# A change to a kernel

A Trainium2 kernel in raw Bass. Each change is traced through the code before it is run; then its result is given, and at the end why.

## The inputs

From the reference program:

~~~python
D_MODEL = 1024
BATCH = 1
SEQ = 512
DEPTH = 2
CHUNK = 64
MEM_LEN = 256
EPS = 1e-6
NEG_INF = -1e30
A_Q_HEADS = 8
A_KV_HEADS = 2
A_HEAD_DIM = 64
A_WINDOW = 128
A_WIN_CHUNKS = A_WINDOW // CHUNK
A_WIDTH = A_Q_HEADS * A_HEAD_DIM
B_HEADS = 4
B_KEY_DIM = 128
B_VAL_DIM = 128
B_WIDTH = B_HEADS * B_VAL_DIM
ROT_BASE = 10000.0
C_WIDTH = D_MODEL
C_CONV = 3
X_HEADS = 4
X_HEAD_DIM = D_MODEL // X_HEADS
EVEN_SPLITS = (A_WIDTH,
               A_KV_HEADS * A_HEAD_DIM,
               A_KV_HEADS * A_HEAD_DIM,
               A_WIDTH,
               B_HEADS * B_KEY_DIM,
               B_HEADS * B_KEY_DIM,
               B_WIDTH,
               B_WIDTH)
EVEN_IN = sum(EVEN_SPLITS)
EVEN_SPLIT_POINTS = tuple(int(p) for p in np.cumsum(EVEN_SPLITS)[:-1])
MIX_WIDTH = A_WIDTH + B_WIDTH
ODD_IN = 4 * C_WIDTH
N_EVEN = (DEPTH + 1) // 2
N_ODD = DEPTH // 2
DEPTH_2 = 1
POOL_WINDOWS = (2, 4, 8, 16)
POOL_GROUPS = 4
POOL_GROUP_DIM = D_MODEL // 8
MLA_HEADS = 8
def setup_inputs(seed=0):
    out = dict(first_inputs(seed))
    for name, value in second_inputs(seed + 1).items():
        if name != "x":
            out[name + "_2"] = value
    return out
def setup_inputs(seed=0):
    import zlib
    import numpy as np
    out = dict(_drawn_inputs(seed))
    spreads = {}
    factors = {'e_norm': 3.01,
     'e_sink': 64.0,
     'o_norm': 2.917,
     'o_conv_b': 3.846,
     'c_norm': 8.0,
     'c_mem_norm': 8.0,
     'gate_b_2': 6.28,
     'q_norm_g_2': 5.214,
     'kv_norm_g_2': 5.827,
     'mem_norm_g_2': 8.0,
     'b_router_group_2': 64.0,
     'b_router_expert_2': 31.384,
     'pool_scale_2': 8.0,
     'ffn_norm_g_2': 4.813}
    for name, (base, spread) in spreads.items():
        noise = np.random.default_rng([zlib.crc32(name.encode()), seed]).standard_normal(out[name].shape)
        drawn = base * np.exp(spread * noise) if base else spread * noise
        out[name] = __import__('jax').numpy.asarray(drawn.astype(out[name].dtype))
    for name, factor in factors.items():
        out[name] = (out[name] * factor).astype(out[name].dtype)
    return out
~~~

## The kernel

This version passes the check below. Parts that the changes do not touch are left out, as marked.

~~~python
from contextlib import ExitStack
import numpy as np
import concourse.bass as bass
from concourse import mybir
F32 = mybir.dt.float32
F32R = mybir.dt.float32r
I32 = mybir.dt.int32
ALU = mybir.AluOpType
ACT = mybir.ActivationFunctionType
AX = mybir.AxisListType
P = 128
T = 512
TT = T // P
D = 1024
KT = D // P
MEM = 256
MT = MEM // P
EPS = 1e-6
NEG = -1e30
BLOCKS = 8
RING = 3
# ... lines 22 to 27 stand in the diff
                  ("conv_w0", 8), ("conv_w1", 8), ("conv_w2", 8), ("conv_b", 8), ("final1", 8), ("mix", 8),
                  ("gate_b0", 8), ("gate_b1", 8), ("gate_b2", 8), ("q_norm", 3), ("kv_norm", 2),
                  ("pool_scale", 4), ("m2_norm", 8), ("ffn", 8), ("final2", 8), ("sink", 8), ("inv2", 1), ("sign2", 1)):
    VECTORS[_name] = (_at, _n)
    _at += _n
N_VECTORS = _at
STREAM = [
    ("e_aq", 4, 4, "each"), ("e_ak", 1, 1, "each"), ("e_bq", 4, 4, "each"), ("e_bk", 4, 4, "each"),
    ("e_av", 1, 1, "each"), ("e_bv", 4, 4, "last"),
    ("e_ag", 4, 4, "each"), ("e_bg", 4, 4, "each"), ("e_out", 8, 8, "each"),
    ("k0", 8, 8, "each"), ("v0a", 4, 2, "last"), ("v0b", 4, 2, "last"), ("q0", 8, 8, "each"),
    ("o0", 8, 8, "each"),
    ("conv", 32, 32, "each"), ("o_out", 8, 8, "each"),
    ("k1", 8, 8, "each"), ("v1a", 4, 2, "last"), ("v1b", 4, 2, "last"), ("q1", 8, 8, "each"),
    ("o1", 8, 8, "each"),
    ("qd", 3, 3, "each"), ("kvd", 2, 2, "each"), ("kr", 2, 2, "each"),
    ("uv0", 1, 4, "each"), ("uk0", 1, 4, "each"), ("uq0", 3, 8, "last"),
    ("uv1", 1, 4, "each"), ("uk1", 1, 4, "each"), ("uq1", 3, 8, "last"),
    ("br_mla", 16, 16, "each"),
    ("pool", 4, 4, "each"), ("pool_w", 1, 4, "each"), ("g_pool", 12, 16, "each"),
    ("k2", 4, 4, "each"), ("v2", 4, 2, "last"), ("xq", 4, 4, "each"), ("g_mem", 12, 16, "each"),
# ... lines 49 to 61 left out
        else:
            _used += 1
            RELEASE.append(("used", _used))
    _u += _n
    _a += _accs
# ... lines 67 to 73 stand in the diff
            return ctx.enter_context(nc.sbuf_tensor(name, shape, dt))
        def sem(name):
            return ctx.enter_context(nc.semaphore(name))
        w_ring = sb("w_ring", [P, RING, D])
        hi_ring = sb("hi_ring", [P, RING, D], F32R)
        lo_ring = sb("lo_ring", [P, RING, D], F32R)
        X = sb("X", [P, KT, T])
        xa_hi = sb("xa_hi", [P, KT, T], F32R)
        xa_lo = sb("xa_lo", [P, KT, T], F32R)
        yb_hi = sb("yb_hi", [P, KT, T], F32R)
# ... lines 84 to 86 left out
        U = sb("U", [P, KT, T])
        arena = sb("arena", [P, 11264])
        sumsq = sb("sumsq", [P, T])
        RB = sb("RB", [P, T])
        RBm = sb("RBm", [P, MEM])
        sq = sb("sq", [P, 2, T])
        ident = sb("ident", [P, P])
        ones = sb("ones", [P, P])
# ... lines 95 to 108 left out
        G = ps("G", [P, BANKS, T])
        S = ps("S", [P, 2, T])
        TR = ps("TR", [P, T])
        O = ps("O", [P, T])
        def V(name, j):
            return vec[:, VECTORS[name][0] + j:VECTORS[name][0] + j + 1]
        def A(lo, *shape):
            n = int(np.prod(shape))
            v = arena[:, lo:lo + n]
            if len(shape) == 2:
                v = v.rearrange("p (a b) -> p a b", a=shape[0])
            return v
# ... lines 121 to 126 left out
        low = sem("unit_low")
# ... lines 128 to 151 left out
        dve_order = sem("dve_order")
# ... lines 153 to 166 left out
        rope_f = sem("rope_arg")
        rope_s = sem("rope_sine")
        rt_land = sem("router_landed")
        h2_ready = sem("h2_ready")
        rt_full = sem("router_full")
# ... lines 172 to 188 stand in the diff
                 ("c1", KT, T, 1), ("f1", KT, T, 0), ("mix", KT, T, 1), ("qd", 3, T, 1), ("kvd", 2, T, 1),
                 ("m2", KT, MEM, 1), ("ffn", KT, T, 0), ("f2", KT, T, 0)]
        NB = {}
        tiles = splits = 0
        for i, (name, n, w, split) in enumerate(NORMS):
            NB[name] = (i, tiles, splits, n, w, split)
# ... lines 195 to 228 left out
        xk, xv = A(0, KT, MEM), A(2048, 2, D)
        xP, xPT = A(4096, 2, T), [A(5120, 4, T), A(7168, 4, T)]
        c_gb, c_gc, c_u, c_z, c_cv = A(0, T), A(512, T), A(1024, T), A(1536, T + 2), A(2560, T)
        c_gl, c_gs, c_y32 = A(3072, 2, T), A(4096, 2, T), A(5120, 2, T)
        RBq, RBk = A(0, T), A(512, T)
        krope = A(1024, 2, T)
        cos2, sin2 = A(2048, T), A(2560, T)
        cosq, sinq = A(3072, T), A(3584, T)
        maskc = A(4096, P)
        qrope = A(4992, 2, T)
        vh = A(6016, 4, T)
        mP, mPT = A(8064, 2, T), A(9088, 4, T)
        qn, kn = U[:, 0:4, :], U[:, 4:8, :]
        b_gl, b_gs, b_tmp = A(8064, 2, T), A(9088, 2, T), A(10112, T)
        pu, pa, pb_ = A(0, T + 16), A(528, T + 16), A(1056, T + 16)
        edge = A(1600, 4, 16)
        p_y32 = A(1664, 2, T)
        m2raw, q2 = A(0, KT, MEM), A(0, 4, T)
        k2t, v2t = A(2048, 4, MEM), A(3072, 2, T)
        P2, PT2 = A(4096, 2, T), [A(5120, 4, T), A(5120, 4, T)]
        rw = A(0, KT, 36)
        r_b, r_iota = A(288, 36), A(324, 32)
# ... lines 251 to 264 stand in the diff
            sp.dma_start(vec[:, :], vectors).then_inc(boot, 16)
            sp.dma_start(ident[:, :], ident_in).then_inc(boot, 16)
            sp.dma_start(X[:, :, :], x_in).then_inc(x_land, 16)
            sp.dma_start(cosT, tables[0]).then_inc(boot, 16)
            sp.dma_start(sinT, tables[1]).then_inc(boot, 16)
            sp.dma_start(RBm[:, :], window).then_inc(boot, 16)
            for n in range(RING):
                sp.dma_start(w_ring[:, n, :], stream[n]).then_inc(landed[n], 16)
            with sp.Fori(1, UNITS_PADDED // RING) as r:
                for s in range(RING):
                    sp.wait_ge(low, r * RING + (s + 1 - RING))
                    sp.dma_start(w_ring[:, s, :],
                                 stream[bass.ds(r * RING + s, 1)].rearrange("a p n -> (a p) n")
# ... lines 278 to 308 stand in the diff
            sp.wait_ge(stored, 16 * KT)
        @block.gpsimd
        def _(pool):
            nc.gpsimd.memset(ones[:, :], 1.0).then_inc(consts, 1)
            nc.gpsimd.memset(eps[:, :], EPS).then_inc(consts, 1)
            def lows(first, last):
                with pool.Fori(first // RING, last // RING) as r:
                    for s in range(RING):
                        pool.wait_ge(high, r * RING + (s + 1))
                        nc.gpsimd.tensor_tensor(lo_ring[:, s, :], w_ring[:, s, :], hi_ring[:, s, :],
                                                ALU.subtract).then_inc(low, 1)
            lows(0, UNITS_PADDED)
        @block.scalar
        def _(act):
            act.wait_ge(consts, 2)
            act.wait_ge(boot, 80)
            state = {"high": 0}
            def highs_through(n):
                while state["high"] <= min(n, UNITS_PADDED - 1):
                    m = state["high"]
                    act.wait_ge(landed[m % RING], 16 * (m // RING + 1))
                    if m >= RING:
                        kind, value = RELEASE[m - RING]
                        act.wait_ge(full if kind == "full" else used, value)
                    nc.scalar.activation(hi_ring[:, m % RING, :], w_ring[:, m % RING, :], ACT.Copy).then_inc(high, 1)
# ... lines 334 to 336 left out
            def norm_tile(name, f, src, gain, dst, ready):
                i, base, sbase, n, w, split = NB[name]
                act.wait_ge(*ready)
                if base + f >= 2:
                    act.wait_ge(ssq, base + f - 1)
                if f == 0 and i > 0:
                    act.wait_ge(bc_full, i)
                nc.scalar.activation(sq[:, (base + f) % 2, 0:w], src, ACT.Square).then_inc(xsq, 1)
                if split:
                    nc.scalar.activation(dst, src, ACT.Identity, scale=gain).then_inc(xhi, 1)
            def norm_root(name, width):
                i, _, _, n, w, _ = NB[name]
                act.wait_ge(col_full, i + 1)
                nc.scalar.activation(root[:, 0:w // P], O[:, 0:w // P], ACT.Sqrt, bias=eps[:, :],
                                     scale=1.0 / width).then_inc(col_root, 1)
# ... lines 352 to 363 left out
            def copy_t(u, dst, width, shape=None):
# ... lines 365 to 368 left out
                nc.scalar.activation(dst, src, ACT.Copy).then_inc(pt_ready, 1)
            def high_of(ready, src, dst):
                act.wait_ge(*ready)
                nc.scalar.activation(dst, src, ACT.Copy).then_inc(y_high, 1)
# ... lines 373 to 400 left out
            for h in range(4):
# ... lines 402 to 404 left out
                nc.scalar.activation(sq[:, 0, :], O[:, :], ACT.Square).then_inc(rsq, 1)
# ... lines 406 to 408 left out
                nc.scalar.activation(ret_root, TR[:, :], ACT.Sqrt, bias=eps[:, :], scale=1.0 / P).then_inc(rroot, 1)
                high_of((y_ready, YB["ret"] + h + 1), e_y32[:, h % 2, :], yb_hi[:, 4 + h, :])
            def mem_norm(name, raw, landed_sem, gain):
                for f in range(KT):
                    norm_tile(name, f, raw[:, f, :], V(gain, f), mem_hi[:, f, :], (landed_sem, 16))
# ... lines 414 to 455 left out
            act.dma_start(cosq.bitcast(I32), positions).then_inc(pos_land, 16)
# ... lines 457 to 521 left out
            for u in range(8):
                if u + 1 < 8:
                    one2(u + 1)
                hp, t = divmod(u, TT)
                copy_t(base + u, PT2[0][:, :, t * P:(t + 1) * P], T, True)
                if t == TT - 1:
                    for e in range(2):
                        j = 2 * hp + e
                        high_of((o_full, OB["x2"] + j + 1), O[:, :], yb_hi[:, j, :])
            branch("g_mem", GB["mem"], "gate_b2")
            act.dma_start(rw, router_w).then_inc(rt_land, 16)
            act.dma_start(r_b, router_b).then_inc(rt_land, 16)
            act.dma_start(r_iota, iota_in).then_inc(rt_land, 16)
# ... lines 535 to 555 stand in the diff
            dve.wait_ge(consts, 2)
            dve.wait_ge(boot, 80)
            state = {"n": 0}
            def note(ins):
                ins.then_inc(dve_order, 1)
                state["n"] += 1
            def settle():
                dve.wait_ge(dve_order, state["n"])
            def do(ins):
                note(ins)
                settle()
            def norm_tile(name, f, src, gain, hi, lo):
                i, base, sbase, n, w, split = NB[name]
                if split:
                    dve.wait_ge(xhi, sbase + f + 1)
                    nc.vector.scalar_tensor_tensor(lo, src, gain, hi, ALU.mult, ALU.subtract).then_inc(xlo, 1)
                dve.wait_ge(xsq, base + f + 1)
                if f == 0:
                    if i:
                        dve.wait_ge(col_full, i)
                    nc.vector.tensor_copy(sumsq[:, 0:w], sq[:, (base + f) % 2, 0:w]).then_inc(ssq, 1)
                else:
                    dve.wait_ge(ssq, base + f)
                    nc.vector.tensor_tensor(sumsq[:, 0:w], sumsq[:, 0:w], sq[:, (base + f) % 2, 0:w],
                                            ALU.add).then_inc(ssq, 1)
            def norm_cols(name, dst):
                i, _, _, n, w, _ = NB[name]
# ... lines 583 to 590 left out
            def norm_bc(name, dst):
                i, _, _, n, w, _ = NB[name]
                dve.wait_ge(bc_full, i + 1)
                nc.vector.tensor_copy(dst[:, 0:w], TR[:, 0:w]).then_inc(rb_ready, 1)
# ... lines 595 to 600 left out
            def scaled(a, dst, by, w=T):
                take(a)
                nc.vector.tensor_tensor(dst, G[:, a % BANKS, 0:w], by, ALU.mult).then_inc(evac, 1)
            def by_token(a, dst, col):
                take(a)
                nc.vector.tensor_scalar(dst, G[:, a % BANKS, 0:T], col, None, ALU.mult).then_inc(evac, 1)
            def rotate_pair(a, heads, cos, sin):
# ... lines 608 to 614 left out
                for e in range(2):
                    r = slice(64 * e, 64 * e + 64)
                    note(nc.vector.tensor_tensor(heads[0:64, e, :], rot4[r, 0, :], rot4[r, 1, :], ALU.subtract))
                    ins = nc.vector.tensor_tensor(heads[64:P, e, :], rot4[r, 2, :], rot4[r, 3, :], ALU.add)
# ... lines 619 to 628 left out
            def maxima(u, heads, width, scale, mask=None, mask_at=0, sink=None):
                dve.wait_ge(s_full, u + 1)
                s = S[:, u % 2, 0:heads * width].rearrange("p (h w) -> p h w", h=heads)
                if mask is not None:
                    for h in range(heads):
                        part = S[:, u % 2, h * width + mask_at:(h + 1) * width]
# ... lines 635 to 640 left out
                else:
# ... lines 642 to 644 left out
                    nc.vector.tensor_tensor(snk[:, u % 2, 0:heads], sink, mx[:, u % 2, 0:heads],
                                            ALU.subtract).then_inc(s_max, 1)
                    settle()
            def normalise(u, heads, width, probs, sink=False):
# ... lines 649 to 653 left out
                for h in range(heads):
                    part = probs[:, u % 2, h * width:(h + 1) * width]
# ... lines 656 to 660 left out
            def low_of(src, hi, lo, signal):
                yl["high"] += 1
                dve.wait_ge(y_high, yl["high"])
                nc.vector.tensor_tensor(lo, src, hi, ALU.subtract).then_inc(signal, 1)
# ... lines 665 to 677 left out
            nc.vector.tensor_tensor(ak[64:P, 1, :], G[64:P, a % BANKS, :], RB[64:P, :], ALU.mult).then_inc(evac, 1)
# ... lines 679 to 735 left out
            def residual(stage, norm, gain):
                for f in range(KT):
                    a = ACC0[stage] + f
                    take(a)
                    nc.vector.tensor_tensor(X[:, f, :], X[:, f, :], G[:, a % BANKS, :], ALU.add).then_inc(evac, 1)
# ... lines 741 to 811 left out
            for dst, quarter in ((cos2, 0.25), (sin2, 0.0)):
# ... lines 813 to 819 left out
                nc.vector.tensor_scalar(dst, dst, -float(np.float32(np.pi)), None, ALU.max).then_inc(rope_f, 1)
# ... lines 821 to 842 left out
            for half in range(2):
# ... lines 844 to 851 left out
                for e in range(2):
                    a = ACC0[f"uq{half}"] + 4 + 2 * e
                    take(a + 1)
                    nc.vector.tensor_tensor(sq[:, 0, :], G[:, a % BANKS, :], cosq, ALU.mult).then_inc(evac, 1)
                    do(nc.vector.tensor_tensor(sq[:, 1, :], G[:, (a + 1) % BANKS, :], sinq, ALU.mult))
                    dve.wait_ge(evac, a + 1)
                    nc.vector.tensor_tensor(qrope[:, e, :], sq[:, 0, :], sq[:, 1, :], ALU.add).then_inc(evac, 1)
# ... lines 859 to 882 left out
            for g in range(4):
# ... lines 884 to 896 left out
                nc.vector.tensor_tensor(y[:, 0:16], y[:, 0:16], pu[:, 16:32], ALU.subtract).then_inc(y_ready, 1)
# ... lines 898 to 904 left out
            def branch(stage, g0, last=False):
                for f in range(0, KT, 2):
# ... lines 907 to 909 left out
                    for e in range(2):
# ... lines 911 to 915 left out
                        ins = nc.vector.tensor_tensor(U[:, f + e, :], U[:, f + e, :], b_tmp, ALU.add)
# ... lines 917 to 928 left out
            for j in range(4):
                scaled(ACC0["xq"] + j, q2[:, j, :], RB[:, :])
# ... lines 931 to 934 left out
            for u in range(8):
# ... lines 936 to 938 left out
                if u % TT == TT - 1:
                    for e in range(2):
                        j = u // TT * 2 + e
                        low_of(O[:, :], yb_hi[:, j, :], yb_lo[:, j, :], o_free)
            branch("g_mem", GB["mem"], last=True)
            for f in range(KT):
                low_of(U[:, f, :], xa_hi[:, f, :], xa_lo[:, f, :], y_low)
            residual("w_out", "ffn", None)
            norm_end("ffn", rc, RB)
# ... lines 948 to 953 stand in the diff
                note(nc.vector.tensor_tensor(r_lg[:, t, :], S[:, 0, t * 36:(t + 1) * 36], r_b, ALU.add))
            settle()
            lg, le = r_lg[:, :, 0:GROUPS], r_lg[:, :, GROUPS:36]
            def spread(v, n):
                return v.unsqueeze(2).broadcast_to([P, TT, n])
            def first_of(logits, top, n, scratch, index, onehot):
                do(nc.vector.tensor_reduce(top, logits, AX.X, ALU.max))
                do(nc.vector.tensor_tensor(scratch, logits, spread(top, n), ALU.is_equal))
                do(nc.vector.tensor_scalar(scratch, scratch, -64.0, 64.0, ALU.mult, ALU.add))
                iota = r_iota[:, 0:n].unsqueeze(1).broadcast_to([P, TT, n])
                do(nc.vector.tensor_tensor(scratch, scratch, iota, ALU.add))
                do(nc.vector.tensor_reduce(index, scratch, AX.X, ALU.min))
                do(nc.vector.tensor_tensor(onehot, iota, spread(index, n), ALU.is_equal))
            goh = r_t[1][:, :, 0:GROUPS]
            first_of(lg, r_s[0], GROUPS, r_t[2][:, :, 0:GROUPS], r_s[1], goh)
            nc.vector.tensor_tensor(r_t[0][:, :, 0:GROUPS], lg, spread(r_s[0], GROUPS), ALU.subtract).then_inc(rt_d, 1)
            dve.wait_ge(rt_e, 1)
            do(nc.vector.tensor_reduce(r_s[2], r_t[0][:, :, 0:GROUPS], AX.X, ALU.add))
            do(nc.vector.reciprocal(r_s[3], r_s[2]))
            do(nc.vector.tensor_scalar(goh, goh, -NEG, NEG, ALU.mult, ALU.add))
            for t in range(TT):
                note(nc.vector.tensor_tensor(r_t[3][:, t, :].rearrange("p (g e) -> p g e", g=GROUPS),
                                             le[:, t, :].rearrange("p (g e) -> p g e", g=GROUPS),
                                             goh[:, t, :].unsqueeze(2).broadcast_to([P, GROUPS, EPG]), ALU.add))
            settle()
            first_of(r_t[3], r_s[4], EXPERTS, r_t[2], r_s[5], r_t[4])
# ... lines 980 to 985 stand in the diff
            do(nc.vector.tensor_tensor(r_s[12], r_s[11], r_s[3], ALU.mult))
# ... lines 987 to 1008 stand in the diff
            for f in range(KT):
                nc.vector.scalar_tensor_tensor(U[:, f, :], X[:, f, :], V("final2", f), RB[:, :], ALU.mult,
                                               ALU.mult).then_inc(fin, 1)
        @block.tensor
        def _(pe):
            pe.wait_ge(consts, 2)
            pe.wait_ge(boot, 80)
            def mm(*args, **kw):
                return nc.tensor.matmul(*args, **kw)
            def three(out_ap, n, cols, hi, lo, first, last, weights_move=False):
                wh, wl = hi_ring[:, n % RING, cols], lo_ring[:, n % RING, cols]
                for i, (w, x) in enumerate(((wh, hi), (wh, lo), (wl, hi))):
                    a, b = (x, w) if weights_move else (w, x)
                    ins = mm(out_ap, a, b, start=first and i == 0, stop=last and i == 2)
                return ins
            def bank_free(a):
                if a >= BANKS:
                    pe.wait_ge(evac, a - BANKS + 1)
            def unit_ready(n):
                pe.wait_ge(low, n + 1)
            def tile(name, i, hi, lo, w=T, acc=None, k0=0, k=KT, part=0, ready=None):
# ... lines 1030 to 1033 left out
                for kk in range(k):
                    if ready:
                        pe.wait_ge(*ready(kk))
# ... lines 1037 to 1040 left out
            def wide(name, units, tiles, hi, lo, k0=0, k=KT):
# ... lines 1042 to 1045 left out
                for i in range(units):
                    n = UNIT0[name] + i
                    unit_ready(n)
                    for t in range(tiles):
                        for q in range(per):
                            kk = i * per + q
# ... lines 1052 to 1058 left out
            def norm_cols(name):
                i, base, _, n, w, _ = NB[name]
# ... lines 1061 to 1064 left out
            def norm_bc(name):
                i, _, _, _, w, _ = NB[name]
                pe.wait_ge(diag, i + 1)
                mm(TR[:, 0:w], ones[:, :], sq[:, 0, 0:w], start=True, stop=True).then_inc(bc_full, 1)
# ... lines 1069 to 1140 left out
            for h in range(4):
# ... lines 1142 to 1161 left out
                mm(TR[:, :], ones[:, :], sq[:, 0, :], start=True, stop=True).then_inc(rsum, 1)
            norm("m0")
            def project(stage, hi, lo, base=None, sems=None):
                for f in range(KT):
                    tile(stage, f, hi, lo, ready=(lambda kk: (sems, base + kk + 1)) if f == 0 else None)
            project("e_out", yb_hi, yb_lo, YL["swa"], y_low)
            def cross(i, norm_name):
# ... lines 1169 to 1179 left out
                pe.wait_ge(rb_ready, NB[norm_name][0] + 1)
# ... lines 1181 to 1234 left out
            pe.wait_ge(rb_ready, NB["kvd"][0] + 1)
            for half in range(2):
# ... lines 1237 to 1253 left out
                pe.wait_ge(evac, ACC0[f"uq{half}"] + 8)
                def scores(u):
# ... lines 1256 to 1261 left out
                    mm(s, qrope[:, hh // 2, q], krope[:, hh % 2, 0:w], start=False, stop=True).then_inc(s_full, 1)
# ... lines 1263 to 1300 left out
            pe.wait_ge(rb_ready, NB["m2"][0] + 1)
# ... lines 1302 to 1311 left out
            for u in range(8):
# ... lines 1313 to 1315 left out
                hp, t = divmod(u, TT)
                if t == TT - 1:
                    pe.wait_ge(pt_ready, base + u + 1)
                    for h in range(2):
# ... lines 1320 to 1322 left out
                        for m in range(MT):
                            ins = mm(O[:, :], v2t[:, m, j * P:(j + 1) * P], PT2[0][:, 2 * h + m, :],
                                     start=m == 0, stop=m == MT - 1)
                        ins.then_inc(o_full, 1)
            branch("g_mem", 0, lambda kk: (o_free, 24 + kk + 1))
            project("w_out", xa_hi, xa_lo, YL["merged"], y_low)
            norm("ffn")
            pe.wait_ge(rt_land, 48)
            for t in range(TT):
                for kk in range(KT):
                    pe.wait_ge(h2_ready, kk + 1)
# ... lines 1334 to 1365 stand in the diff
    return w.reshape(k, P, w.shape[1]).transpose(1, 0, 2).reshape(P, k * w.shape[1])
def units(w, n=P):
    return [blocks(w[:, c:c + n])[:, i:i + D] for c in range(0, w.shape[1], n)
            for i in range(0, w.shape[0] // P * n, D)]
def lay_out_stream(i):
# ... lines 1371 to 1374 left out
    def paired(w):
        return w.reshape(D, 2, 4, 64).transpose(0, 2, 1, 3).reshape(D, 512)
    def halves(w):
        return w.reshape(D, 2, 2, 2, 64).transpose(0, 1, 3, 2, 4).reshape(D, 512)
# ... lines 1379 to 1383 left out
    ya = w_out[0:512].reshape(2, 4, 64, D).transpose(1, 0, 2, 3).reshape(512, D)
# ... lines 1385 to 1398 left out
    for half in range(2):
# ... lines 1400 to 1445 left out
    return np.concatenate(parts, axis=1)
def shape_tables():
# ... lines 1448 to 1459 left out
    causal = np.where(np.arange(P)[None, :] <= np.arange(P)[:, None], 0.0, NEG)
    w = 2 ** (np.arange(4)[:, None] + 1)
    edge = np.broadcast_to(1.0 / np.minimum(np.arange(16)[None, :] + 1, w), (P, 4, 16))
    f = np.float32
    return rotary, decay.astype(f), window.astype(f), causal.astype(f), np.ascontiguousarray(edge, dtype=f)
def kernel(**inputs):
# ... lines 1466 to 1472 left out
    router_b = np.concatenate([i["b_router_group_2"][0], i["b_router_expert_2"][0]])
    gu = np.concatenate([i["w_gate_e_2"][0], i["w_up_e_2"][0]], axis=2)
    arrays = {
        "stream": lay_out_stream(i),
        "x_in": feature_major(i["x"][0]), "mem_in": feature_major(i["mem"][0]),
        "mem2_in": feature_major(i["mem_2"][0]), "vectors": lay_out_vectors(i),
        "rotary": rotary, "decay": decay, "window": window, "causal": causal, "edge": edge,
        "positions": np.broadcast_to(i["positions_2"].astype(np.int32), (P, T)),
# ... lines 1481 to 1486 stand in the diff
    arrays = {k: np.ascontiguousarray(v) for k, v in arrays.items()}
# ... lines 1488 to 1498 stand in the diff
~~~

## The check

Each version is built for the chip and then run in the instruction-level simulator with its race detector on. The run must end, and the outputs must be finite and agree with the reference within bounds. A version can fail by a data race, a semaphore race, a deadlock, NaN or inf, wrong values, a read of memory that it has not written, or a refusal by the build. The simulator fills memory that was never written with NaN and refuses most reads of bytes that still belong to an earlier tile.

## Change 1, to the kernel above

~~~diff
--- before.py
+++ after.py
@@ -22,6 +22,9 @@
 BANKS = 4
 EXPERTS, GROUPS, FFN = 32, 4, 256
 EPG = EXPERTS // GROUPS
+SLOTS = 64
+PAIRS = EXPERTS // 2
+ROUNDS = T // SLOTS
 VECTORS = {}
 _at = 0
 for _name, _n in (("e_norm", 8), ("c_norm0", 8), ("c_norm1", 8), ("m_norm0", 8), ("m_norm1", 8), ("o_norm", 8),
@@ -67,7 +70,7 @@
 UNITS = _u
 UNITS_PADDED = -(-UNITS // RING) * RING
 def build(nc, stream, x_in, mem_in, mem2_in, vectors, tables, decay, window, causal, pool_edge, positions, ident_in,
-          router_w, router_b, iota_in, w_gu, w_dn, weights_dram, out):
+          router_w, router_b, iota_in, slot_in, before_in, w_gu, w_dn, out):
     ctx = ExitStack()
     with ctx:
         def sb(name, shape, dt=F32):
@@ -172,17 +175,34 @@
         rt_d = sem("router_arg")
         rt_e = sem("router_exp")
         rt_w = sem("router_weights")
-        wt_full = sem("weights_t_full")
-        wt_sb = sem("weights_t")
-        wt_out = sem("weights_stored")
+        tm_full = sem("by_token_full")
+        tm_hi = sem("by_token_high")
+        tm_lo = sem("by_token_low")
+        rk_land = sem("rank_tables_landed")
+        m_ready = sem("assigned_ready")
+        rk_full = sem("rank_full")
+        flag = sem("overflow_known")
         ex_gu = [sem(f"expert_gu{i}") for i in range(2)]
-        ex_d = sem("expert_down")
-        ex_w = [sem(f"expert_w{i}") for i in range(2)]
-        eh_full = sem("expert_h_full")
+        ex_dn = [sem(f"expert_down{i}") for i in range(2)]
+        sel_done = sem("select_ready")
+        ws_full = sem("slot_weight_full")
+        ws_ready = sem("slot_weight_ready")
+        ws_half = sem("slot_weight_half")
+        slots_up = sem("slots_moved")
+        ga_full = sem("gathered")
+        xg_a = sem("gathered_copied_a")
+        xg_d = sem("gathered_copied_d")
+        st_full = sem("select_t_full")
+        st_ready = sem("select_t_ready")
+        gu_full = sem("gate_up_full")
         eh_silu = sem("expert_silu")
-        eh_act = sem("expert_act")
-        ey_full = sem("expert_y_full")
-        ey_add = sem("expert_y_added")
+        a_ready = sem("hidden_ready")
+        dn_full = sem("down_full")
+        ys_h = sem("result_high")
+        ys_l = sem("result_low")
+        sc_full = sem("scattered")
+        x_add = sem("moe_added")
+        moe_end = sem("moe_end")
         fin = sem("final_tiles")
         stored = sem("out_stored")
         NORMS = [("e", KT, T, 1), ("m0", KT, MEM, 1), ("c0", KT, T, 1), ("o", KT, T, 1), ("m1", KT, MEM, 1),
@@ -251,14 +271,23 @@
         r_lg = A(356, 4, 36)
         r_t = [A(512 + 128 * i, 4, 32) for i in range(8)]
         r_s = [A(1536 + 4 * i, 4) for i in range(16)]
-        wct = A(1664, T)
         gu_w = [A(4096, KT, 512), A(0, KT, 512)]
-        dn_w = A(8192, 2, D)
-        ex_a = A(10240, 2, T)
-        def xsilu(j):
-            return RB[:, :] if j == 0 else sumsq[:, :]
-        def ybank(f):
-            return (S[:, 0, :], S[:, 1, :], TR[:, :], O[:, :])[f % 4]
+        dn_w = [A(8192, 2, D), w_ring[:, 0:2, :]]
+        rank, wc = A(10240, 4, EXPERTS), A(10368, 4, EXPERTS)
+        slot_id = A(10496, P)
+        before = A(10624, P)
+        wslot = A(10752, 2)
+        count_max, overflow = A(10756, 1), A(10757, 1).bitcast(I32)
+        counts = A(10760, EXPERTS)
+        tok_hi = xa_hi[:, :, :].rearrange("p (t a) c -> p t (a c)", t=TT)
+        tok_lo = xa_lo[:, :, :].rearrange("p (t a) c -> p t (a c)", t=TT)
+        sel = [yb_hi[:, i, :].rearrange("p (t s) -> p t s", t=TT) for i in range(2)]
+        sel_t = [yb_hi[:, 2 + i, :] for i in range(2)]
+        ys_hi = yb_hi[:, 4:6, :]
+        ys_lo = yb_hi[:, 6:8, :]
+        xg = U[:, 0:2, :].rearrange("p a (b c) -> p (a b) c", c=P)
+        hid = U[:, 2, :].rearrange("p (j e s) -> p j e s", j=2, e=2)
+        silu_g = RB[:, 0:2 * P]
         block = ctx.enter_context(nc.Block())
         @block.sync
         def _(sp):
@@ -278,31 +307,26 @@
                                  ).then_inc(landed[s], 16)
             sp.wait_ge(evac, ACC0["g_mem"] + 16)
             sp.dma_start(gu_w[0], w_gu[0]).then_inc(ex_gu[0], 16)
-            sp.dma_start(dn_w, w_dn[0]).then_inc(ex_d, 16)
-            sp.wait_ge(wt_sb, 1)
-            sp.dma_start(weights_dram, wct[0:EXPERTS, :]).then_inc(wt_out, 16)
-            sp.wait_ge(wt_out, 16)
+            sp.dma_start(dn_w[0], w_dn[0]).then_inc(ex_dn[0], 16)
+            sp.wait_ge(low, UNITS_PADDED)
+            sp.dma_start(dn_w[1], w_dn[1]).then_inc(ex_dn[1], 16)
+            sp.wait_ge(flag, 1)
             sp.dma_start(gu_w[1], w_gu[1]).then_inc(ex_gu[1], 16)
-            for s in range(2):
-                sp.dma_start(sq[:, s, :], weights_dram[s:s + 1, :].broadcast_to([P, T])).then_inc(ex_w[s], 16)
-            def next_gu(r, s):
-                sp.wait_ge(eh_full, r * 4 + (2 * s - 2))
-                sp.dma_start(gu_w[s], w_gu[bass.ds(r * 2 + s, 1)].rearrange("a p k n -> (a p) k n")
-                             ).then_inc(ex_gu[s], 16)
-                sp.wait_ge(eh_act, r * 4 + (2 * s - 2))
-                sp.dma_start(sq[:, s, :], weights_dram[bass.ds(r * 2 + s, 1), :].broadcast_to([P, T])
-                             ).then_inc(ex_w[s], 16)
-            def next_dn(r, s):
-                sp.wait_ge(ey_full, r * 16 + 8 * s)
-                sp.dma_start(dn_w, w_dn[bass.ds(r * 2 + s, 1)].rearrange("a p k n -> (a p) k n")
-                             ).then_inc(ex_d, 16)
-            sp.wait_ge(ey_full, KT)
-            sp.dma_start(dn_w, w_dn[1]).then_inc(ex_d, 16)
-            with sp.Fori(1, EXPERTS // 2) as r:
-                next_gu(r, 0)
-                next_dn(r, 0)
-                next_gu(r, 1)
-                next_dn(r, 1)
+            def pair_loads(it, r):
+                for e in range(2):
+                    sp.wait_ge(gu_full, it * 2 + (e - 1))
+                    sp.dma_start(gu_w[e], w_gu[bass.ds(r * 2 + e, 1)].rearrange("a p k n -> (a p) k n")
+                                 ).then_inc(ex_gu[e], 16)
+                sp.wait_ge(dn_full, it * 2)
+                for e in range(2):
+                    sp.dma_start(dn_w[e], w_dn[bass.ds(r * 2 + e, 1)].rearrange("a p k n -> (a p) k n")
+                                 ).then_inc(ex_dn[e], 16)
+            with sp.Fori(1, PAIRS) as r:
+                pair_loads(r, r)
+            with sp.If(sp.value_load(overflow[0:1, 0:1]) > 0):
+                with sp.Fori(1, ROUNDS) as rd:
+                    with sp.Fori(0, PAIRS) as r:
+                        pair_loads(rd * PAIRS + r, r)
             for f in range(KT):
                 sp.wait_ge(fin, f + 1)
                 sp.dma_start(out[:, f, :], U[:, f, :]).then_inc(stored, 16)
@@ -535,21 +559,51 @@
             act.wait_ge(full, ACC0["g_mem"] + 16)
             for f in range(KT):
                 high_of((y_ready, YB["merged"] + f + 1), U[:, f, :], xa_hi[:, f, :])
+            act.dma_start(slot_id, slot_in).then_inc(rk_land, 16)
+            act.dma_start(before, before_in).then_inc(rk_land, 16)
             residual("w_out", "ffn", None)
             norm_root("ffn", D)
+            for i in range(2 * TT):
+                act.wait_ge(tm_full, i + 1)
+                t, c = divmod(i, 2)
+                nc.scalar.activation(tok_hi[:, t, c * T:(c + 1) * T], G[:, i % BANKS, :], ACT.Copy).then_inc(tm_hi, 1)
             for i, (dst, src) in enumerate(((r_s[1], None), (r_s[9], r_s[8]))):
                 act.wait_ge(rt_d, i + 1)
                 if i == 0:
                     nc.scalar.activation(r_t[0][:, :, 0:4], r_t[0][:, :, 0:4], ACT.Exp).then_inc(rt_e, 1)
                 else:
                     nc.scalar.activation(dst, src, ACT.Exp).then_inc(rt_e, 1)
-            with act.Fori(0, EXPERTS) as e:
-                for j in range(2):
-                    act.wait_ge(eh_full, e * 2 + (j + 1))
-                    nc.scalar.activation(xsilu(j), G[:, 2 * j, :], ACT.Silu).then_inc(eh_silu, 1)
+            def take_tokens(it, b):
+                act.wait_ge(ga_full, it * 2 + 1)
+                nc.scalar.activation(xg[:, 0:4, :], G[:, 0, :].rearrange("p (a b) -> p a b", b=P),
+                                     ACT.Copy).then_inc(xg_a, 1)
+                act.wait_ge(st_full, it + 1)
+                nc.scalar.activation(sel_t[b], TR[:, :], ACT.Copy).then_inc(st_ready, 1)
+            def pair(it, b, more=True):
+                act.wait_ge(gu_full, it * 2 + 2)
+                nc.scalar.activation(silu_g, O[:, 0:2 * P], ACT.Silu).then_inc(eh_silu, 1)
+                act.wait_ge(ws_ready, it + 1)
+                for c in range(2):
+                    act.wait_ge(dn_full, it * 2 + (c + 1))
+                    nc.scalar.activation(ys_hi[:, c, :], G[:, 2 + c, :], ACT.Copy,
+                                         scale=wslot[:, b:b + 1]).then_inc(ys_h, 1)
+                if more:
+                    take_tokens(it + 1, 1 - b)
+            def round_of(rd):
+                first = rd * PAIRS
+                take_tokens(first, 0)
+                pair(first, 0)
+                with act.Fori(0, PAIRS // 2 - 1) as r:
+                    for half in range(2):
+                        pair(r * 2 + (first + (1 + half)), 1 - half)
+                pair(first + (PAIRS - 1), 1, more=False)
+            round_of(0)
+            act.wait_ge(flag, 1)
+            with act.If(act.value_load(overflow[0:1, 0:1]) > 0):
+                with act.Fori(1, ROUNDS) as rd:
+                    round_of(rd)
             for f in range(KT):
-                i, base, _, _, w, _ = NB["f2"]
-                norm_tile("f2", f, X[:, f, :], None, None, (ey_add, EXPERTS * KT))
+                norm_tile("f2", f, X[:, f, :], None, None, (moe_end, 1))
             norm_root("f2", D)
         @block.vector
         def _(dve):
@@ -948,6 +1002,11 @@
             for f in range(KT):
                 nc.vector.scalar_tensor_tensor(U[:, f, :], X[:, f, :], V("ffn", f), RB[:, :], ALU.mult,
                                                ALU.mult).then_inc(h2_ready, 1)
+            for i in range(2 * TT):
+                dve.wait_ge(tm_hi, i + 1)
+                t, c = divmod(i, 2)
+                nc.vector.tensor_tensor(tok_lo[:, t, c * T:(c + 1) * T], G[:, i % BANKS, :],
+                                        tok_hi[:, t, c * T:(c + 1) * T], ALU.subtract).then_inc(tm_lo, 1)
             dve.wait_ge(rt_land, 48)
             dve.wait_ge(rt_full, 1)
             for t in range(TT):
@@ -980,6 +1039,14 @@
             do(nc.vector.scalar_tensor_tensor(r_t[3], r_t[4], 2 * NEG, r_t[3], ALU.mult, ALU.add))
             first_of(r_t[3], r_s[6], EXPERTS, r_t[2], r_s[7], r_t[5])
             nc.vector.tensor_tensor(r_s[8], r_s[6], r_s[4], ALU.subtract).then_inc(rt_d, 1)
+            nc.vector.tensor_tensor(r_t[6], r_t[4], r_t[5], ALU.add).then_inc(m_ready, 1)
+            dve.wait_ge(m_ready, 1)
+            dve.wait_ge(rk_full, 1)
+            do(nc.vector.scalar_tensor_tensor(rank, S[:, 1, 0:P].rearrange("p (t e) -> p t e", t=TT), 1.0, r_t[6],
+                                              ALU.add, ALU.mult))
+            note(nc.vector.tensor_scalar(rank, rank, -1.0, None, ALU.add))
+            do(nc.vector.tensor_reduce(count_max, S[:, 1, P:P + EXPERTS], AX.X, ALU.max))
+            do(nc.vector.tensor_scalar(overflow, count_max, SLOTS + 0.5, None, ALU.is_gt))
             dve.wait_ge(rt_e, 2)
             do(nc.vector.tensor_scalar(r_s[10], r_s[9], 1.0, None, ALU.add))
             do(nc.vector.reciprocal(r_s[11], r_s[10]))
@@ -987,22 +1054,67 @@
             do(nc.vector.tensor_tensor(r_s[13], r_s[12], r_s[9], ALU.mult))
             do(nc.vector.tensor_tensor(r_t[4], r_t[4], spread(r_s[12], EXPERTS), ALU.mult))
             do(nc.vector.tensor_tensor(r_t[5], r_t[5], spread(r_s[13], EXPERTS), ALU.mult))
-            nc.vector.tensor_tensor(r_t[4], r_t[4], r_t[5], ALU.add).then_inc(rt_w, 1)
-            dve.wait_ge(wt_full, 1)
-            nc.vector.tensor_copy(wct[0:EXPERTS, :], TR[0:EXPERTS, :]).then_inc(wt_sb, 1)
-            with dve.Fori(0, EXPERTS // 2) as r:
-                for s in range(2):
-                    dve.wait_ge(ex_w[s], r * 16 + 16)
-                    for j in range(2):
-                        dve.wait_ge(eh_silu, r * 4 + (2 * s + j + 1))
-                        nc.vector.tensor_tensor(xsilu(j), xsilu(j), G[:, 2 * j + 1, :], ALU.mult
-                                                ).then_inc(dve_order, 1)
-                        dve.wait_ge(dve_order, r * 4 + (state["n"] + 2 * s + j + 1))
-                        nc.vector.tensor_tensor(ex_a[:, j, :], xsilu(j), sq[:, s, :], ALU.mult).then_inc(eh_act, 1)
-                    for f in range(KT):
-                        dve.wait_ge(ey_full, r * 16 + (KT * s + f + 1))
-                        nc.vector.tensor_tensor(X[:, f, :], X[:, f, :], ybank(f), ALU.add).then_inc(ey_add, 1)
-            state["n"] += 2 * EXPERTS
+            nc.vector.tensor_tensor(wc, r_t[4], r_t[5], ALU.add).then_inc(flag, 1)
+            dve.wait_ge(flag, 1)
+            dve.wait_ge(rk_land, 32)
+            do(nc.vector.memset(hid, 0.0))
+            nc.vector.memset(counts[:, 0:1], 0.0).then_inc(x_add, KT)
+            dve.wait_ge(x_add, KT)
+            def select(it, r, b):
+                ids = slot_id.rearrange("p (e s) -> p e s", e=2).unsqueeze(1).broadcast_to([P, TT, 2, SLOTS])
+                places = rank[:, :, bass.ds(r * 2, 2)].unsqueeze(3).broadcast_to([P, TT, 2, SLOTS])
+                nc.vector.tensor_tensor(sel[b].rearrange("p t (e s) -> p t e s", e=2), places, ids,
+                                        ALU.is_equal).then_inc(sel_done, 1)
+            def take_tokens(it, b):
+                dve.wait_ge(ws_full, it + 1)
+                nc.vector.tensor_copy(wslot[0:SLOTS, b:b + 1], O[0:SLOTS, 0:1]).then_inc(ws_half, 1)
+                nc.vector.tensor_copy(wslot[SLOTS:P, b:b + 1], O[SLOTS:P, 1:2]).then_inc(ws_ready, 1)
+                dve.wait_ge(ga_full, it * 2 + 2)
+                nc.vector.tensor_copy(xg[:, 4:8, :], G[:, 1, :].rearrange("p (a b) -> p a b", b=P)).then_inc(xg_d, 1)
+            def pair(it, r, b, scatter=True, more=True, ahead=True):
+                dve.wait_ge(eh_silu, it + 1)
+                for e in range(2):
+                    s = slice(e * SLOTS, (e + 1) * SLOTS)
+                    g = silu_g.rearrange("p (j s) -> p j s", j=2)[:, :, s]
+                    u = O[:, 2 * P:4 * P].rearrange("p (j s) -> p j s", j=2)[:, :, s]
+                    nc.vector.tensor_tensor(hid[:, :, e, s], g, u, ALU.mult).then_inc(a_ready, 1)
+                if ahead:
+                    dve.wait_ge(st_full, it + 1)
+                    select(it + 2, r + 2 if not more else r + 2, b)
+                if scatter:
+                    add_scattered(it - 1)
+                for c in range(2):
+                    dve.wait_ge(ys_h, it * 2 + (c + 1))
+                    nc.vector.scalar_tensor_tensor(ys_lo[:, c, :], G[:, 2 + c, :], wslot[:, b:b + 1],
+                                                   ys_hi[:, c, :], ALU.mult, ALU.subtract).then_inc(ys_l, 1)
+                if more:
+                    take_tokens(it + 1, 1 - b)
+            def add_scattered(k):
+                for f in range(KT):
+                    dve.wait_ge(sc_full, k * KT + (f + 1))
+                    dve.wait_ge(x_add, k * KT + (f + 1))
+                    nc.vector.tensor_tensor(X[:, f, :], X[:, f, :], S[:, f % 2, :], ALU.add).then_inc(x_add, 1)
+            def round_of(rd):
+                first = rd * PAIRS
+                select(first, 0, 0)
+                select(first + 1, 1, 1)
+                take_tokens(first, 0)
+                pair(first, 0, 0, scatter=False)
+                with dve.Fori(0, PAIRS // 2 - 2) as r:
+                    for half in range(2):
+                        pair(r * 2 + (first + (1 + half)), r * 2 + (1 + half), 1 - half)
+                pair(first + (PAIRS - 3), PAIRS - 3, 1)
+                pair(first + (PAIRS - 2), PAIRS - 2, 0, ahead=False)
+                pair(first + (PAIRS - 1), PAIRS - 1, 1, more=False, ahead=False)
+                add_scattered(first + (PAIRS - 1))
+            round_of(0)
+            with dve.If(dve.value_load(overflow[0:1, 0:1]) > 0):
+                with dve.Fori(1, ROUNDS) as rd:
+                    dve.wait_ge(sel_done, rd * PAIRS)
+                    nc.vector.tensor_scalar(slot_id, slot_id, float(SLOTS), None, ALU.add).then_inc(slots_up, 1)
+                    dve.wait_ge(slots_up, rd)
+                    round_of(rd)
+            nc.vector.memset(counts[:, 1:2], 0.0).then_inc(moe_end, 1)
             for f in range(KT):
                 norm_tile("f2", f, X[:, f, :], None, None, None)
             norm_end("f2", rc, RB)
@@ -1334,32 +1446,88 @@
                     ins = mm(S[:, 0, t * 36:(t + 1) * 36], U[:, kk, t * P:(t + 1) * P], rw[:, kk, :],
                              start=kk == 0, stop=kk == KT - 1)
             ins.then_inc(rt_full, 1)
-            pe.wait_ge(rt_w, 1)
-            for t in range(TT):
-                ins = nc.tensor.transpose(TR[0:EXPERTS, t * P:(t + 1) * P], r_t[4][:, t, :], ident[:, :])
-            ins.then_inc(wt_full, 1)
-            pe.wait_ge(wt_sb, 1)
-            with pe.Fori(0, EXPERTS // 2) as r:
-                for s in range(2):
-                    pe.wait_ge(ex_gu[s], r * 16 + 16)
-                    for j in range(2):
-                        for part in range(2):
-                            for kk in range(KT):
-                                c = part * 256 + j * P
-                                ins = mm(G[:, 2 * j + part, :], gu_w[s][:, kk, c:c + P], U[:, kk, :],
-                                         start=kk == 0, stop=kk == KT - 1)
-                        ins.then_inc(eh_full, 1)
-                    pe.wait_ge(ex_d, r * 32 + (16 * s + 16))
-                    pe.wait_ge(eh_act, r * 4 + (2 * s + 2))
-                    for f in range(KT):
-                        if f >= 4 or s:
-                            pe.wait_ge(ey_add, r * 16 + (8 * s + f - 3))
-                        for kk in range(2):
-                            ins = mm(ybank(f), dn_w[:, kk, f * P:(f + 1) * P], ex_a[:, kk, :], start=kk == 0,
-                                     stop=kk == 1)
-                        ins.then_inc(ey_full, 1)
-                    if s:
-                        pe.wait_ge(ey_add, r * 16 + 16)
+            for i in range(2 * TT):
+                t, c = divmod(i, 2)
+                if i >= BANKS:
+                    pe.wait_ge(tm_lo, i - BANKS + 1)
+                for q in range(4):
+                    ins = nc.tensor.transpose(G[:, i % BANKS, q * P:(q + 1) * P], U[:, 4 * c + q, t * P:(t + 1) * P],
+                                              ident[:, :])
+                ins.then_inc(tm_full, 1)
+            pe.wait_ge(m_ready, 1)
+            pe.wait_ge(rk_land, 32)
+            for t in range(TT + 1):
+                last = t if t < TT else TT - 1
+                for q in range(last + 1):
+                    w = before if q == t else ones[:, :]
+                    ins = mm(S[:, 1, t * EXPERTS:(t + 1) * EXPERTS], w, r_t[6][:, q, :], start=q == 0, stop=q == last)
+            ins.then_inc(rk_full, 1)
+            pe.wait_ge(tm_lo, 2 * TT)
+            pe.wait_ge(flag, 1)
+            def take_tokens(it, r, b):
+                pe.wait_ge(sel_done, it + 1)
+                for t in range(TT):
+                    ins = mm(O[:, 0:2], sel[b][:, t, :].bitcast(F32), wc[:, t, bass.ds(r * 2, 2)], start=t == 0,
+                             stop=t == TT - 1)
+                ins.then_inc(ws_full, 1)
+                for f in range(KT):
+                    for t in range(TT):
+                        for i, part in enumerate((tok_hi, tok_lo)):
+                            ins = mm(G[:, f // 4, (f % 4) * P:(f % 4 + 1) * P], part[:, t, f * P:(f + 1) * P],
+                                     sel[b][:, t, :], start=t == 0 and i == 0, stop=t == TT - 1 and i == 1)
+                    if f % 4 == 3:
+                        ins.then_inc(ga_full, 1)
+                for t in range(TT):
+                    ins = nc.tensor.transpose(TR[:, t * P:(t + 1) * P], sel[b][:, t, :].bitcast(F32), ident[:, :])
+                ins.then_inc(st_full, 1)
+            def scatter(k, b):
+                pe.wait_ge(ys_l, k * 2 + 2)
+                pe.wait_ge(st_ready, k + 1)
+                for f in range(KT):
+                    pe.wait_ge(x_add, k * KT + (KT + f - 1))
+                    for i, part in enumerate((ys_hi, ys_lo)):
+                        ins = mm(S[:, f % 2, :], part[:, f // 4, (f % 4) * P:(f % 4 + 1) * P], sel_t[b],
+                                 start=i == 0, stop=i == 1)
+                    ins.then_inc(sc_full, 1)
+            def pair(it, r, b, before_it=True, more=True):
+                pe.wait_ge(xg_a, it + 1)
+                pe.wait_ge(xg_d, it + 1)
+                for e in range(2):
+                    pe.wait_ge(ex_gu[e], it * 16 + 16)
+                    s = slice(e * SLOTS, (e + 1) * SLOTS)
+                    for part in range(2):
+                        for j in range(2):
+                            c = part * FFN + j * P
+                            o = O[:, part * 2 * P + j * P + e * SLOTS:part * 2 * P + j * P + (e + 1) * SLOTS]
+                            for k in range(KT):
+                                ins = mm(o, gu_w[e][:, k, c:c + P], xg[:, k, s], start=k == 0, stop=k == KT - 1)
+                    ins.then_inc(gu_full, 1)
+                if before_it:
+                    scatter(it - 1, 1 - b)
+                pe.wait_ge(a_ready, it * 2 + 2)
+                for e in range(2):
+                    pe.wait_ge(ex_dn[e], it * 16 + 16)
+                for c in range(2):
+                    for e in range(2):
+                        for j in range(2):
+                            ins = mm(G[:, 2 + c, :], hid[:, j, e, :], dn_w[e][:, j, c * T:(c + 1) * T],
+                                     start=e == 0 and j == 0, stop=e == 1 and j == 1)
+                    ins.then_inc(dn_full, 1)
+                if more:
+                    take_tokens(it + 1, r + 1, 1 - b)
+            def round_of(rd):
+                first = rd * PAIRS
+                take_tokens(first, 0, 0)
+                pair(first, 0, 0, before_it=False)
+                with pe.Fori(0, PAIRS // 2 - 1) as r:
+                    for half in range(2):
+                        pair(r * 2 + (first + (1 + half)), r * 2 + (1 + half), 1 - half)
+                pair(first + (PAIRS - 1), PAIRS - 1, 1, more=False)
+                scatter(first + (PAIRS - 1), 1)
+            round_of(0)
+            with pe.If(pe.value_load(overflow[0:1, 0:1]) > 0):
+                with pe.Fori(1, ROUNDS) as rd:
+                    round_of(rd)
             norm("f2")
 def blocks(w):
     k = w.shape[0] // P
@@ -1481,6 +1649,8 @@
         "ident": np.eye(P, dtype=np.float32),
         "router_w": router.reshape(KT, P, 36).transpose(1, 0, 2), "router_b": np.broadcast_to(router_b, (P, 36)),
         "iota": np.broadcast_to(np.arange(EXPERTS, dtype=np.float32), (P, EXPERTS)),
+        "slots": np.broadcast_to(np.arange(P, dtype=np.float32) % SLOTS, (P, P)),
+        "before": np.triu(np.ones((P, P), np.float32), 1),
         "w_gu": gu.reshape(EXPERTS, KT, P, 2 * FFN).transpose(0, 2, 1, 3),
         "w_dn": i["w_down_e_2"][0].reshape(EXPERTS, 2, P, D).transpose(0, 2, 1, 3),
     }
@@ -1488,11 +1658,11 @@
     nc = _bacc.Bacc("TRN2", target_bir_lowering=False, num_devices=1)
     args = [nc.dram_tensor(f"in_{k}_dram", v.shape, mybir.dt.from_np(v.dtype), kind="ExternalInput").ap() for k, v in arrays.items()]
     names = dict(zip(arrays, args))
-    spread = nc.dram_tensor("routing_dram", (EXPERTS, T), F32, kind="Internal").ap()
     out = nc.dram_tensor("out_dram", (P, KT, T), F32, kind="ExternalOutput").ap()
     build(nc, names["stream"], names["x_in"], names["mem_in"], names["mem2_in"], names["vectors"], names["rotary"],
           names["decay"], names["window"], names["causal"], names["edge"], names["positions"], names["ident"],
-          names["router_w"], names["router_b"], names["iota"], names["w_gu"], names["w_dn"], spread, out)
+          names["router_w"], names["router_b"], names["iota"], names["slots"], names["before"],
+          names["w_gu"], names["w_dn"], out)
     r = _run(nc, [{f"in_{k}_dram": v for k, v in arrays.items()}], core_ids=[0])
     got = r.results[0]["out_dram"]
     return np.ascontiguousarray(got.transpose(2, 1, 0)).reshape(1, T, D)
~~~

### Trace

1. Hunks in order.
 - Constants: SLOTS 64, PAIRS 16, ROUNDS 8. `build` loses `weights_dram` and gains `slot_in`, `before_in`.
 - Semaphores: weight-transpose and per-expert ones go; about 27 new ones come.
 - Arena views: `gu_w` at 4096 and 0; `dn_w` at 8192 and in `w_ring[:, 0:2]`; small tables 10240 to 10792. `tok_hi/lo` lie on xa, `sel`, `sel_t`, `ys` on `yb_hi`, `xg` and `hid` on U.
 - SP: pair loads and a conditional extra loop.
 - ACT: two table loads, token-major copies, pair pipeline on TR, O and G.
 - DVE: low parts, rank, overflow, select, hidden, scatter-add.
 - PE: transposes, rank matmuls, gather, gate/up, down, scatter.
 - Host: two tables; the DRAM scratch tensor is removed.

2. Arena layout. rank 10240–10368, wc to 10496, slot_id to 10624, before to 10752, wslot to 10754, count_max 10756, overflow 10757, counts 10760–10792; the arena has 11264. `dn_w[0]` ends at 10240. Does the `slot_id` load hit `b_tmp` (10112–10624)? ACT issues it after `high_of((y_ready, YB["merged"] + f + 1), ...)` for f=7, which needs the merged U tiles complete, so the adds that read b_tmp are done. Closed.

3. `gu_w[1]` covers 0–4096, the router scratch. Its first load waits `flag` 1, carried by the DVE write of `wc`, after the last read of r_t[4], r_t[5]. PE's reads of r_t[6] ended before `rk_full`, ACT's Exp before `rt_e` 2; DVE waited for both. rank, wc and slot_id lie outside. `dn_w[1]` waits `low` at UNITS_PADDED: Pool's last subtraction has read w_ring, and each waited on `high`. Closed.

4. Token-major copies. PE writes G bank i%4, for i>=4 waiting `tm_lo` i-3; i=4 waits 1, so bank 0 has been read by ACT (`tm_hi`) and then DVE. For i<4 the w_out banks were drained before `h2_ready`. Column c*512+q*128 holds feature tile 4c+q, matching `f * P`. xa was last read by w_out matmuls earlier on PE. Closed.

5. Rank. `np.triu(..., 1)` gives before[p,m]=1 for p<m, so the product counts earlier tokens; earlier tiles use ones. t=4 takes q=0..3 with ones into columns 128–160: counts. Groups share a bank but each finishes before the next `start`, so clearing the bits harms nothing (the Trainium skill, PSUM page, says bits are cleared and data kept). `(S + 1) * m - 1` gives -1 when unassigned, which matches no slot. `overflow` is written as 0/1 in int32, before `flag`; SP, ACT and PE wait for flag before loading it, and DVE waits too. Closed.

6. `memset(counts[:, 0:1]).then_inc(x_add, KT)` adds 8 from a compute engine. The Trainium skill's overview says compute semaphores go by 1. Is it refused? The programming model says they "can" increment by 1, and its `then_inc` takes a value. No printed line refuses 8, but this remains a small open risk. Arithmetic: PE scatter k=0 f=0 waits 7, f=1 waits 8: met by the seed. f=2 waits 9, the add of f=0, freeing bank 0. For k=1 f=0 the wait is 15, the add of k=0 f=6, same bank. DVE waits `k * KT + (f + 1)`: k=1 f=0 waits 9, the earlier write of X[0]. Closed.

7. Trip counts. DVE: it 0, then r=0..5 gives 1..12, then 13, 14, 15. PE and ACT: 0, r=0..6 gives 1..14, then 15. Parities agree (it=13 uses b=1). Selects: 0 and 1 up front, then it+2 for it 0..13: 16 per round, as `sel_done, rd * PAIRS` assumes. Select of it+2 waits `st_full` it+1, behind PE's last read of that sel buffer. Closed.

8. O. take_tokens(it) writes O[:,0:2]; DVE copies both halves into wslot, then issues the G1 copy carrying `xg_d`. PE gate/up of it waits `xg_d` it+1. Does that cover the O reads? They precede on the same DVE queue. The VectorE page says the next operation does not start until the pipe empties; it warns only that this does not order a read after write. O is only read here. ACT Silu waits gu_full 2it+2, DVE reads O after `eh_silu`, and PE's next write follows `a_ready` 2it+2. No two engines are on O together. Closed.

9. G0/G1: PE rewrites them after xg_a and xg_d of the previous pair. ACT reads bank 0 after ga_full 2it+1 while PE is in bank 1. G2/G3: down of it follows scatter(it-1), which waits `ys_l` 2it; DVE's read follows `ys_h`. ACT in G3 and DVE in G2 are different banks. Closed.

10. TR. PE transposes it+1 in pair(it); scatter(it-1) there waits only `st_ready` it. Could ACT still be copying TR for it? PE also waited `a_ready` 2it+2, which needs `eh_silu` it+1; the Silu sits behind that TR copy on ACT, a strict FIFO. The TR read is therefore older. sel_t[1-b] is rewritten after st_full it+2, behind scatter(it-1) on PE. Closed.

11. SBUF reuse. xg is rewritten after ga_full of it+1, later on PE than gate/up of it. hid: DVE writes after Silu(it), after gate/up(it), after down(it-1). Its cross-expert halves were zeroed once; only own halves are rewritten. The U tiles had their last router and transpose reads before `flag`. wslot[1-b] for it+1 is written after ys_h and ys_lo of it, so it-1's readers are done. DVE's own scalar read of wslot follows ys_h, which waited `ws_ready`. Closed.

12. SP. Pair 1: e=0 waits gu_full 1, e=1 waits 2, down waits dn_full 2. Pair 15: 29, 30, 30. PE waits it*16+16 on each: 256 at 15. Each semaphore has one load in flight. Extra rounds continue with rd*16+r. Closed.

13. Deadlock. PE in pair(1): gate/up 1, scatter(0) needing ys_l 2 (DVE pair 0) and x_add. DVE in pair(1): hidden 1 needs Silu 1, select 3 needs st_full 2, adds of scatter 0, then ys_lo. ACT: Silu 1, then dn_full. PE's down 1 needs a_ready 4, already given before the adds. No cycle. The last pair's scatter is added by the trailing `add_scattered`. Closed.

14. Operands. F32R meets F32R in gather and scatter; sel is bitcast to F32 for the weight matmul and transposes. `ACT.Copy` takes a per-partition `scale`, a form not seen elsewhere in the printed code. The ScalarE page allows pointer scales generally but says Copy has its own operand handling; it does not forbid this. Select has three free dimensions, which fits the three-dimensional tensor_tensor layout. Dynamic `bass.ds` on rank and wc stays within 32 columns: r=15 reads 30–31.

15. End. `moe_end` is on a memset behind the last X adds; ACT then reads X. No wait on x_add stands between, so order rests on DVE's pipeline draining before the next operation, which the VectorE page states as a start gap rather than a visibility fence. The memset starts only after the pipe empties and completes later still; the adds are older than its increment. wslot's first half, covered by `ws_ready` alone, rests on the same order. This is a residual detector risk, not a shown fault.

16. Weighing. No certain failure appears. The residual risks are the step-of-8 increment, Copy with a pointer scale, and signals covering earlier DVE writes. The riskiest new access is PE rewriting TR for the next pair; `pe.wait_ge(a_ready, it * 2 + 2)` closes it through ACT's FIFO. The forecast is a pass.

Verdict before the run: it passes the check (chance of passing: 75 in 100).

### Result

The version passed the check.

## Why change 1 passed

A near version deadlocked:

~~~text
DeadlockException: Deadlock detected!
simulate(): machine quiescent with 57 timeline(s) still parked — deadlock:
  core 0 I-102: parked on SemWait { wait: SyncWait { sync_type: semaphore, id: 160, ant_name: Some("overflow_known"), wait_mode: sem_ge_imm, wait_value: Some(1), wait_reg: None }, receive_overhead_ns: 0 }
  core 0 I-12221: parked on SemWait { wait: SyncWait { sync_type: semaphore, id: 156, ant_name: Some("by_token_low"), wait_mode: sem_ge_imm, wait_value: Some(1), wait_reg: None }, receive_overhead_ns: 29 }
~~~

From that version to this one:

~~~diff
--- before.py
+++ after.py
@@ -564,4 +564,8 @@
             residual("w_out", "ffn", None)
             norm_root("ffn", D)
+            for i in range(2 * TT):
+                act.wait_ge(tm_full, i + 1)
+                t, c = divmod(i, 2)
+                nc.scalar.activation(tok_hi[:, t, c * T:(c + 1) * T], G[:, i % BANKS, :], ACT.Copy).then_inc(tm_hi, 1)
             for i, (dst, src) in enumerate(((r_s[1], None), (r_s[9], r_s[8]))):
                 act.wait_ge(rt_d, i + 1)
@@ -570,8 +574,4 @@
                 else:
                     nc.scalar.activation(dst, src, ACT.Exp).then_inc(rt_e, 1)
-            for i in range(2 * TT):
-                act.wait_ge(tm_full, i + 1)
-                t, c = divmod(i, 2)
-                nc.scalar.activation(tok_hi[:, t, c * T:(c + 1) * T], G[:, i % BANKS, :], ACT.Copy).then_inc(tm_hi, 1)
             def take_tokens(it, b):
                 act.wait_ge(ga_full, it * 2 + 1)
~~~

The easiest place to break was the order on ACT between the token copies and the router exponentials. DVE runs `dve.wait_ge(tm_hi, i + 1)` for all eight token copies before it forms the logits and first increments `rt_d`. ACT must therefore issue the `tm_hi` copies before `act.wait_ge(rt_d, i + 1)`, and the passing text does. Each copy then needs only `tm_full`. PE's first four groups of transposes use the four G banks without a `tm_lo` wait, and the later ones follow DVE's subtractions.

The near version had the copy loop after the exponential loop (hunks 1 and 2). By the code, ACT stopped at `rt_d` 1 and DVE at `tm_hi` 1, each waiting for the other. PE then stopped at i=4, where `tm_lo, i - BANKS + 1` is 1: the parked `by_token_low` wait of I-12221 fits that line. `overflow_known` is `flag`, which DVE increments far later; I-102 is likely SP's `sp.wait_ge(flag, 1)`. The message prints neither the `rt_d` nor the `tm_hi` wait, so the cycle itself is read from the code.

The rule comes from the code: on an in-order queue, a wait must not stand ahead of the increment that its own producer needs.

The trace in hindsight. The forecast was right, but the place the near version broke was not traced. Step 4 followed `tm_lo` and `tm_hi` without setting them against `rt_d`. Step 13 closed deadlock from `PE in pair(1)` onward, leaving the router phase out.

Step 15 is false: "The memset starts only after the pipe empties". The VectorE page says an operation that is not held starts earlier. This memset has no input and starts in the same quadrant as the X add's output, so by that model it is not held. Step 8 rests on the same rule and says that the page warns only of a read after a write, which is false for the same reason. Its order still holds by that model: the second `wslot` copy and the G1 copy each read PSUM from a different start quadrant than the copy before, so both are held.

The pass settles, for the checker, the increment of 8 in step 6, Copy with a pointer scale in step 14, and the `moe_end` order in step 15. The chip was not run. The other recounted numbers stand.

To carry over. When a change adds a handshake between two engines ahead of an older one, compare the order of both handshakes on each in-order queue, not only inside the new loop.
